# A change to a kernel

A Trainium2 kernel in raw Bass. Each change is traced through the code before it is run; then its result is given, and at the end why.

## The inputs

From the reference program:

~~~python
D_MODEL = 1024
BATCH = 1
SEQ = 512
DEPTH = 1
HEAD_DIM = 64
ROPE_DIM = HEAD_DIM // 4
ROPE_THETA = 500000.0
DIFF_HEADS = 4
DIFF_V_DIM = 2 * HEAD_DIM
NSA_HEADS = 8
NSA_KV_HEADS = 2
NSA_GROUP = NSA_HEADS // NSA_KV_HEADS
N_BRANCH = 3
CMP_BLOCK = 32
CMP_STRIDE = 16
CMP_HIDDEN = 4 * HEAD_DIM
SEL_BLOCK = 64
SEL_TOP_N = 16
WINDOW = 512
D_FF = 2816
Q_BLOCK = 128
SEL_Q_CHUNK = 64
MIX_WIDTH = DIFF_HEADS * DIFF_V_DIM + NSA_HEADS * HEAD_DIM
IN_SIZES = (DIFF_HEADS * 2 * HEAD_DIM, DIFF_HEADS * 2 * HEAD_DIM, DIFF_HEADS * DIFF_V_DIM,
            NSA_HEADS * HEAD_DIM) + (NSA_KV_HEADS * HEAD_DIM,) * 6 + (NSA_HEADS * N_BRANCH,)
IN_WIDTH = sum(IN_SIZES)
EPS = 1e-6
NEG_INF = -1e30
FORCE_SCORE = 1e9
DEPTH_2 = 2
N_MEM = 256
MIX_WIDTH_2 = D_MODEL
MEM_HEADS = 4
MEM_WIDTH = MEM_HEADS * HEAD_DIM
MAIN_WIDTH = MIX_WIDTH_2 - MEM_WIDTH
SB_HEADS = MAIN_WIDTH // HEAD_DIM
CONV_WIDTH = 3
D_FF_2 = -(-8 * D_MODEL // (3 * 256)) * 256
N_A_LAYERS = DEPTH_2 // 2
def setup_inputs(seed=0):
    out = dict(first_inputs(seed))
    for name, value in second_inputs(seed + 1).items():
        if name != "x":
            out[name + "_2"] = value
    return out
def setup_inputs(seed=0):
    import zlib
    import numpy as np
    out = dict(_drawn_inputs(seed))
    spreads = {}
    factors = {'lambda_k1': 8.0,
     'lambda_q2': 8.0,
     'cmp_pe_k': 8.0,
     'mix_norm_2': 3.147,
     'kv_norm_2': 37.273,
     'ffn_norm_2': 4.401,
     'mem_norm_2': 8.0,
     'final_norm_2': 8.23}
    for name, (base, spread) in spreads.items():
        noise = np.random.default_rng([zlib.crc32(name.encode()), seed]).standard_normal(out[name].shape)
        drawn = base * np.exp(spread * noise) if base else spread * noise
        out[name] = jnp.asarray(drawn.astype(out[name].dtype))
    for name, factor in factors.items():
        out[name] = (out[name] * factor).astype(out[name].dtype)
    return out
~~~

## The kernel

This version passes the check below. Parts that the changes do not touch are left out, as marked.

~~~python
from contextlib import ExitStack
import numpy as np
import concourse.bass as bass
from concourse import mybir
P = 128
S = 512
NT = S // P
D = 1024
KC = D // P
FF = 2816
FC = FF // P
M = 256
DH = 64
# ... lines 14 to 16 left out
NCMP = 31
# ... lines 18 to 20 left out
RING = 4
# ... lines 22 to 26 left out
U0 = {}
_u = 0
for _name, _n in PARTS:
    U0[_name] = _u
# ... lines 31 to 42 left out
K_ONE, K_NEG, K_TRI, K_ID, K_COS, K_SIN, K_ROW = 0, 128, 256, 384, 512, 1024, 1536
NCONST = K_ROW + 32
B_ID, B_CAUSAL, B_STRICT, B_CMP = 0, 128, 256, 384
# ... lines 46 to 49 left out
NIDX, SQ0, ADD0 = {}, {}, {}
_q = _a = 0
for _i, (_name, _n) in enumerate(NORMS):
    NIDX[_name], SQ0[_name], ADD0[_name] = _i, _q, _a
    _q += _n
    _a += max(_n - 1, 0)
PROJ = {
# ... lines 57 to 69 left out
    if part not in MEM_BESIDE or slot < 4:
# ... lines 71 to 78 left out
    return slots.index(slot) if slot in slots else None
OUT_ORDER = {"out1": tuple(range(KC)), "outA": (0, 1, 2, 3, 4, 6, 7, 5), "outB": (6, 7, 0, 1, 2, 3, 4, 5)}
# ... lines 81 to 83 left out
JOBS = {}
_t = _f = _tf = _rf = 0
for _part, _units in PROJ.items():
    JOBS[_part] = []
# ... lines 88 to 98 left out
        elif _kind in ROTARY:
# ... lines 100 to 107 left out
XN = {n: i for i, n in enumerate(
# ... lines 109 to 148 left out
    for part in ("mix1", "mixA", "mixB"):
# ... lines 150 to 162 left out
EVENTS = {part: attention_events(qs) for part, qs in ATT.items()}
QUADS = [x for part in ("mix1", "mixA", "mixB") for x in ATT[part]]
SUB_AT = 6
TILE_END = {t: n for n, t in enumerate(t for t, x in enumerate(ATT["mix1"]) if x["end"] and t >= 4)}
# ... lines 167 to 173 stand in the diff
LAG_T = 4
SB_AHEAD = 4
LAG_V = 6
SBANKS = 6
def program(nc, xT, memT, wstream, small, consts, constsb, out):
    F, R, BF = mybir.dt.float32, mybir.dt.float32r, mybir.dt.bfloat16
    ALU, ACT, AX = mybir.AluOpType, mybir.ActivationFunctionType, mybir.AxisListType
    ctx = ExitStack()
    with ctx:
        def sb(name, shape, dt=F):
            return ctx.enter_context(nc.sbuf_tensor(name, shape, dt))
        def sem(name):
            return ctx.enter_context(nc.semaphore(name))
        X = sb("X", [P, KC, S])
        XH = sb("XH", [P, KC, S], R)
        XL = sb("XL", [P, KC, S], R)
        W = sb("WORK", [P, FC, S])
        RAW = sb("RAW", [P, RING, D])
        WH = sb("WH", [P, RING, KC, P], R)
        WL = sb("WL", [P, RING, KC, P], R)
        HH = sb("HH", [P, 2, S], R)
        HL = sb("HL", [P, 2, S], R)
        RSTD = sb("RSTD", [P, S])
        LNV = sb("LNV", [P, S])
        SQ = sb("SQ", [P, 2, S])
        TMP = sb("TMP", [P, 2, S])
        Y0 = sb("Y0", [P, S])
# ... lines 201 to 203 left out
        PT = sb("PT", [P, 2, S])
        CST = sb("CST", [P, NCONST])
        CSB = sb("CSB", [P, NCONSTB], BF)
        SM = sb("SM", [P, NSMALL])
        MK = sb("MK", [P, 2, 2, M])
        MV = sb("MV", [P, 2, 2, M])
# ... lines 210 to 212 left out
        GATE = sb("GATE", [P, NT, 24])
        LAM = sb("LAM", [P, 8])
        HID = sb("HID", [P, 2, 2, 2 * NCMP])
# ... lines 216 to 218 left out
        RSTDM = sb("RSTDM", [P, M])
        LT = sb("LT", [P, 2, S])
        PS = ctx.enter_context(nc.psum_tensor("PS", [P, 8, S], F))
        Q = W
        V_DIFF = W[:, 14:18, :]
        V_SEL = W[:, 18, :].rearrange("p (t c) -> p t c", t=NT)
        V_WIN = W[:, 19, :].rearrange("p (t c) -> p t c", t=NT)
        V_SB = W[:, 14:20, :].rearrange("p a b -> p (a b)").rearrange("p (t c) -> p t c", t=NT)
        ASLOT = [PB[:, 2, :], PB[:, 3, :], W[:, 20, :], W[:, 21, :]]
        LSLOT = [PB[:, 0, :], PB[:, 1, :], LT[:, 0, :], LT[:, 1, :]]
        ESLOT = [PT[:, 0, :], PT[:, 1, :], TMP[:, 0, :], TMP[:, 1, :]]
        PSLOT = [PB[:, m, :] for m in range(4)] + [W[:, 20, :], W[:, 21, :], Y0[:, :], ACC[:, :]]
        Z = W[:, 16:20, :].rearrange("p a b -> p (a b)").rearrange("p (t c) -> p t c", t=2)[:, :, 0:S + 2]
        BH = HH[:, :, :].rearrange("p a b -> p (a b)")[:, 0:16 * 2 * NCMP].rearrange("p (l n) -> p l n", l=16)
        BL = HL[:, :, :].rearrange("p a b -> p (a b)")[:, 0:16 * 2 * NCMP].rearrange("p (l n) -> p l n", l=16)
        BT = PT[:, :, :].rearrange("p a b -> p (a b)")[:, 0:16 * 2 * NCMP]
        ONES, NEGS, TRI = CST[:, K_ONE:K_ONE + P], CST[:, K_NEG:K_NEG + P], CST[:, K_TRI:K_TRI + P]
        IDF = CST[:, K_ID:K_ID + P]
        COS, SIN = CST[:, K_COS:K_COS + S], CST[:, K_SIN:K_SIN + S]
        MEM_IN = W[:, 0:4, :].rearrange("p a b -> p (a b)")
# ... lines 239 to 245 stand in the diff
            if stage.startswith("mem"):
                c, r = 4 + k // 2, slice((k % 2) * M, (k % 2 + 1) * M)
                return XH[:, c, r], XL[:, c, r]
            return XH[:, k, 0:cols], XL[:, k, 0:cols]
        def gain(name, k):
            return SM[:, GCOL[name] + k:GCOL[name] + k + 1]
# ... lines 252 to 255 left out
        xd_ready, xp_ready = sem("xd_ready"), sem("xp_ready")
        y_copied = sem("y_copied")
# ... lines 258 to 263 left out
        unit_done = sem("unit_done")
        sq_ready = sem("sq_ready")
        sq_added = sem("sq_added")
        ssq_done = sem("ssq_done")
        ln_done = sem("ln_done")
        rstd_ready = sem("rstd_ready")
        sub_ready = sem("sub_ready")
        xh_ready = sem("xh_ready")
        xn_ready = sem("xn_ready")
# ... lines 273 to 275 left out
        gu_free = sem("gu_free")
        h_ready = sem("h_ready")
        hk_hi = sem("hk_hi")
        hk_ready = sem("hk_ready")
# ... lines 280 to 285 stand in the diff
        rotated = [sem(f"rotated{i}") for i in range(2)]
        turned = sem("turned")
        roped = sem("roped")
        qk_done = sem("qk_done")
# ... lines 290 to 312 left out
        def sb_cols(t, width):
            at = (t // 8 % 2) * (P, 2 * P, 0, 0)[t % 8 // 2]
            return slice(at, at + width)
        SBSTEPS = [(2 * c + r, j) for c in range(6) for j in range(NT - 1, -1, -1) for r in range(2)]
# ... lines 317 to 324 stand in the diff
            own = X_ON_DVE[part]
            a = sum(len(X_ON_DVE[p]) for p in POSTS[:POSTS.index(part)])
            if k in own:
                eng.wait_ge(xd_ready, a + own.index(k) + 1)
            else:
                eng.wait_ge(xp_ready, KC * POSTS.index(part) - a + k + 1 - sum(n < k for n in own))
        def mem_piece(k):
            return MEM_IN[:, k * M:(k + 1) * M]
# ... lines 333 to 363 left out
        def _(pool):
            def split_unit(v, i=None):
                s = v % RING
                pool.wait_ge(hi_done, v + 1 if i is None else i * RING + (v + 1))
                pool.tensor_tensor(WL[:, s, :, :].rearrange("p a b -> p (a b)"), RAW[:, s, :],
                                   WH[:, s, :, :].rearrange("p a b -> p (a b)").bitcast(F),
                                   ALU.subtract).then_inc(split_ready, 1)
            def split_units(a, b):
                v = a
                while v < b and v % RING:
                    split_unit(v)
                    v += 1
                turns = (b - v) // RING
                if turns:
                    with pool.Fori(0, turns) as i:
                        for s in range(RING):
# ... lines 380 to 395 stand in the diff
                    pool.wait_ge(sb_hi, t + 1)
# ... lines 397 to 414 stand in the diff
            split_units(U0["outB"] + RING, NLOAD)
        @block.scalar
        def _(act):
            def round_unit(v, i=None):
# ... lines 419 to 423 left out
                else:
                    act.wait_ge(loaded[(v // 2) % LOADS], n if i is None else i * 16 + n)
                act.activation(WH[:, v % RING, :, :].rearrange("p a b -> p (a b)"), RAW[:, v % RING, :],
                               ACT.Copy).then_inc(hi_done, 1)
            def unit(u, i=None):
                act.wait_ge(unit_done, u + 1 if i is None else i * RING + (u + 1))
            def tables():
                act.preload_act_table_set("natural_log_exp_and_others")
            def round_x(src, gain_name, ready, chunks=range(KC)):
                for k in chunks:
                    ready(k)
                    act.activation(split_x(gain_name, k)[0], src(k), ACT.Copy, scale=gain(gain_name, k)
                                   ).then_inc(xh_ready, 1)
            def squares(name, src, n, ready=None, after=None):
                for k in range(n):
                    if ready:
                        ready(k)
                    if k >= 2:
                        act.wait_ge(sq_added, ADD0[name] + max(k - 2, 1))
                    act.activation(SQ[:, k % 2, :], src(k), ACT.Square).then_inc(sq_ready, 1)
                    if after:
                        after(k)
            def rstd(name, n, bank, dst=None, cols=S):
                act.wait_ge(ssq_done, NIDX[name] + 1)
                ln = LNV[:, :] if dst is None else dst
                act.activation(ln, PS[:, bank, 0:cols], ACT.Ln, bias=EPSB[:, 0:1],
                               scale=1.0 / (n * P)).then_inc(ln_done, 1)
                act.wait_ge(ln_done, NIDX[name] + 1)
# ... lines 452 to 458 stand in the diff
                    act.dma_start(MEM_IN, memT).then_inc(mem_in, 16)
                elif 2 <= n < 6:
                    act.wait_ge(mem_in, 16 * (l + 1))
                    for k in (2 * n - 4, 2 * n - 3):
                        act.activation(split_x("mem", k)[0], mem_piece(k), ACT.Copy, scale=gain("mem", k)
                                       ).then_inc(xh_ready, 1)
                elif n == 6 and l == 0:
                    act.activation(MEM_SQ, MEM_IN, ACT.Square).then_inc(mem_sq, 1)
            def pre_norm(name, ready, before_last=None, chunks=range(KC), middle=None, late=None):
                def x(k):
                    return X[:, k, :]
                def wait(k):
                    if k == KC - 1 and before_last:
                        before_last()
                    ready(k)
                round_x(x, name, wait, chunks)
                if middle:
                    middle()
                squares(name, x, KC)
# ... lines 478 to 517 stand in the diff
                    if n < KC - 1:
                        act.wait_ge(xh_used, (KC - 1) * XH_USERS.index(part) + n + 1)
                    else:
                        refill(part, 1, KC - 1)
                    act.wait_ge(x_ready, KC * XU[stage] + k + 1)
                return ready
            def gate_up(l):
                u0 = U0[f"gu{l}"]
                def step(f, slot, i=None):
                    u = u0 + 2 * f
                    unit(u, i)
                    round_unit(u + RING, i)
                    n = FC * l + f + 1
                    act.wait_ge(g_scaled, n if i is None else i * 2 + n)
                    if f >= 2:
                        act.wait_ge(h_ready, n - 2 if i is None else i * 2 + (n - 2))
                    act.activation(SQ[:, slot, :], TMP[:, slot, :], ACT.Silu).then_inc(silu_done, 1)
# ... lines 535 to 541 left out
                for k in range(2):
                    act.wait_ge(h_ready, FC * l + k + 1)
                    act.activation(HH[:, k, :], W[:, k, :], ACT.Copy).then_inc(hk_hi, 1)
                step(FC - 2, 0)
                step(FC - 1, 1)
            def down(l):
# ... lines 548 to 566 left out
            def refill(part, n, off=0):
                for u in range(U0[part] + off, U0[part] + off + n):
                    unit(u)
                    round_unit(u + RING)
            def exps(y):
                for j in range(2 if y["kind"] == "diff" else 1):
                    s, n, q = y["s"] + j, y["n"], y["p"] // 4
                    act.wait_ge(nmax_ready, s + 1)
                    if j:
                        dst = TMP[:, y["m"] % 2, 0:n]
                        if y["p"] >= 2:
                            act.wait_ge(p_ready, y["p"] - 1)
                    else:
                        dst = PSLOT[4 * (q % 2) + y["m"]][:, 0:n]
# ... lines 581 to 629 left out
            def turn(x):
                act.wait_ge(flipped, x["c"])
                src = PS[:, flip_bank(x), :].rearrange("p (t c) -> p t c", t=NT)
                j = x["j"]
                func = ACT.Copy
                if x["kind"] == "mv":
                    dst, src = MV[:, j // 2, :, (j % 2) * P:(j % 2 + 1) * P], src[:, 0:2, :]
                elif x["kind"] == "dv":
                    dst = V_DIFF[:, :, j * P:(j + 1) * P]
                elif x["kind"] == "vs":
                    dst = V_SEL
                elif x["kind"] == "vw":
                    dst = V_WIN
                elif x["kind"] == "sv":
                    dst = V_SB[:, :, j * P:(j + 1) * P]
                else:
                    dst, src, func = GATE[:, :, :], src[:, :, 0:24], ACT.Sigmoid
                act.activation(dst, src, func).then_inc(turned, 1)
# ... lines 648 to 669 left out
            def project(part):
                jobs = JOBS[part]
# ... lines 672 to 708 left out
            def next_input(part, closed):
# ... lines 710 to 715 left out
                for k in chunks:
                    if k < KC - 1:
                        act.wait_ge(xh_used, (KC - 1) * XH_USERS.index(part) + k + 1)
                    if part == "projB":
                        act.activation(XH[:, k, :], X[:, k, :], ACT.Copy, scale=gain("kv", k)).then_inc(xh_ready, 1)
                    else:
# ... lines 722 to 725 left out
                        act.activation(XH[:, k, :], W[:, k, :], ACT.Copy).then_inc(xh_ready, 1)
# ... lines 727 to 732 left out
            round_x(lambda k: X[:, k, :], "ff1_pre", x_loaded, range(2))
            round_unit(1)
            pre_norm("ff1_pre", x_loaded, chunks=range(2, KC), middle=lambda: (round_unit(2), round_unit(3)))
            act.wait_ge(lam_sum, 1)
            act.activation(LAM[:, 2:4], PS[:, 6, 0:2], ACT.Exp).then_inc(lam_exp, 1)
            act.activation(SUMS[:, :, :].rearrange("p a b -> p (a b)"), CST[:, K_NEG:K_NEG + 2 * P],
                           ACT.Copy).then_inc(sums_ready, 1)
# ... lines 740 to 748 stand in the diff
            act.activation(KCT[:, 0:NCMP], PS[:, 6, 0:NCMP], ACT.Copy).then_inc(cmp_taken, 1)
            act.activation(VC[0:NCMP, :], PS[0:NCMP, 7, 0:P], ACT.Copy).then_inc(cmp_taken, 1)
            attention("mix1")
            split_tile(NT - 1)
            post_norm("mix_post", "out1")
            pre_norm("ff2_pre", x_normed("out1"))
# ... lines 755 to 763 stand in the diff
            pre_norm("ffnA", xh_left("outA", "mixA"))
            gate_up(2)
            down(2)
            tables()
            pre_norm("mixB", x_updated("ffnA"), lambda: refill("down2", 2, FC - 2))
# ... lines 769 to 782 left out
            round_o(OUT_ORDER["outB"], lambda k: act.wait_ge(sb_o, k + 1) if k < 6 else
# ... lines 784 to 793 left out
        def _(pe):
            def three(o, wh, wl, xh, xl, start, stop):
                pe.matmul(o, wh, xh, start=start, stop=False)
                pe.matmul(o, wh, xl, start=False, stop=False)
                return pe.matmul(o, wl, xh, start=False, stop=stop)
            def have(u, i=None):
                pe.wait_ge(split_ready, u + 1 if i is None else i * RING + (u + 1))
            def features(u, bank, stage, cols=S, first=False, i=None, release=False):
                have(u, i)
                for k in range(KC):
                    if first:
                        pe.wait_ge(xn_ready, KC * XN[stage] + k + 1)
                    mm = three(PS[:, bank, 0:cols], WH[:, u % RING, k, :], WL[:, u % RING, k, :],
                               *split_x(stage, k, cols), k == 0, k == KC - 1)
# ... lines 808 to 814 stand in the diff
                    if k == 0 or n == 0:
                        if (u, bank) == units[0] and not alone:
                            for v, _ in units:
                                have(v)
                        elif alone:
# ... lines 820 to 825 stand in the diff
                               *split_x(stage, k), k == 0, k == KC - 1)
# ... lines 827 to 852 stand in the diff
                    pe.wait_ge(sq_ready, SQ0[name] + 1)
                    src = SQ[:, 0, :]
                else:
                    pe.wait_ge(sq_added, ADD0[name] + KC - 1)
                    src = ACC[:, :]
                pe.matmul(PS[:, bank, :], ONES, src, start=True, stop=True).then_inc(ssq_done, 1)
            def gate_up(l, stage):
                u0 = U0[f"gu{l}"]
                n = SIDE[stage]
                side_by_side([(u0 + j, j) for j in range(n)], stage, 2 if stage == "ff1" else 0)
                for j in range(n, 4):
                    if j == SSQ_AT[stage]:
# ... lines 865 to 867 left out
                        if l == 0:
                            pe.wait_ge(lam_prod, 1)
                            pe.matmul(PS[:, 6, 0:2], ONES, LAM[:, 0:2], start=True, stop=True).then_inc(lam_sum, 1)
# ... lines 871 to 878 left out
            def down(l):
                u0 = U0[f"down{l}"]
                def step(k, order=range(KC), i=None):
# ... lines 882 to 884 left out
                    pe.wait_ge(hk_ready, n if i is None else i * RING + n)
                    for c in order:
                        if k == 0 and c == 0:
                            pe.wait_ge(gu_free, FC * (l + 1))
                        mm = three(PS[:, c, :], WH[:, u % RING, c, :], WL[:, u % RING, c, :],
                                   HH[:, k % 2, :], HL[:, k % 2, :], k == 0, False)
                    mm.then_inc(unit_done, 1)
                step(0, (4, 5, 6, 7, 0, 1, 2, 3))
                step(1)
                with pe.Fori(0, (FC - 2) // RING - 1) as i:
                    for s in range(RING):
                        step(2 + s, i=i)
                for k in range(FC - RING, FC - 2):
# ... lines 898 to 918 stand in the diff
            def flip(x):
                f = x["f"]
                pe.wait_ge(taken, x["t"] + 1)
                if x["kind"] == "sv" and x["j"] < 2:
# ... lines 923 to 926 left out
                for t in range(2 if x["kind"] == "mv" else NT):
                    mm = pe.transpose(PS[:, flip_bank(x), t * P:(t + 1) * P], turned_in[:, t * P:(t + 1) * P], IDF)
                mm.then_inc(flipped, 1)
            def compress(x):
                kv, t, u = int(x["kind"] == "w1v"), x["j"], x["u"]
                have(u)
                if t == 0:
# ... lines 934 to 936 left out
                    else:
                        pe.wait_ge(rstd_ready, NIDX["mix_pre"] + 1)
                for n in range(4):
# ... lines 940 to 945 left out
                    mm = pe.matmul(o, BH[:, l, :], wl, start=False, stop=l == 15)
                mm.then_inc(unit_done, 1)
            def hidden_turned(kv):
                pe.wait_ge(hid_raw, kv + 1)
                for hc in range(2):
                    mm = pe.transpose(PS[:, 7, hc * DH:hc * DH + 2 * NCMP],
# ... lines 952 to 965 left out
            def sb_tail(t):
# ... lines 967 to 970 left out
                for n in range(NT - j):
                    col, width, m = n * P, w - n * P, SUMS[:, 1 if n == 0 else 0, :]
                    for part in (XH, XL):
                        mm = pe.matmul(bank[:, col:w], m, part[:, (t - 2 * n) % 8, sb_cols(t - 2 * n, width)], start=False,
                                       stop=n == NT - j - 1 and part is XL, skip_group_check=True)
                mm.then_inc(sb_tri, 1)
# ... lines 977 to 991 left out
            def project(part, stage, norm=None):
                jobs = JOBS[part]
                side = SIDE.get(stage, 1)
                mem = JOBS[MEM_BY[part]] if part in MEM_BY else None
# ... lines 996 to 1005 stand in the diff
                    if side > 1 and i < side:
                        pass
                    elif "n" not in x:
                        compress(x)
                    else:
                        if x["free"] > 0:
                            pe.wait_ge(taken, x["free"])
                        if x["after"]:
# ... lines 1014 to 1016 left out
                        if part == "kv" and i == len(jobs) - 1:
                            pe.wait_ge(taken, jobs[i - 2]["t"] + 1)
# ... lines 1019 to 1029 left out
                    if k is not None:
                        if k == 0:
                            pe.wait_ge(taken, jobs[3]["t"] + 1)
# ... lines 1033 to 1049 left out
            def two_scores(part, ys):
# ... lines 1051 to 1055 left out
                for y in ys:
# ... lines 1057 to 1066 left out
                    mm = pe.matmul(PS[:, score_bank(y), 0:n], Q[r, c, i * P:(i + 1) * P], k, start=True,
# ... lines 1068 to 1072 left out
                for y in ys:
                    i = y["tile"]
                    if kind == "cmp":
                        mm = pe.matmul(PS[:, y["s"] % 4, 0:n], IDB, CSB[:, B_CMP + 32 * i:B_CMP + 32 * i + n],
                                       start=False, stop=True)
                    else:
                        mm = pe.matmul(PS[:, y["s"] % 4, n - P:n], IDB, CSB[:, B_CAUSAL:B_CAUSAL + P],
# ... lines 1080 to 1092 left out
            def transposes(x, b):
# ... lines 1094 to 1096 left out
                for y in x["members"]:
# ... lines 1098 to 1104 left out
                    mm = pe.transpose(PS[0:kp, 4 + e % 2, n * P:(n + 1) * P], src[:, b * P:b * P + kp], IDF)
                mm.then_inc(tr_done, 1)
            def values(part, x, b):
# ... lines 1108 to 1123 left out
                for g in range(2):
# ... lines 1125 to 1134 left out
                    mm = pe.matmul(o, v, PT[0:kp, e % 2, g * w:(g + 1) * w], start=start, stop=stop,
# ... lines 1136 to 1160 left out
            def output(part, stage):
                order = OUT_ORDER[part]
                for units in ((0, 1), (2,), (3,), (4,), (5,), (6,), (7,)):
                    for j in units:
                        have(U0[part] + j)
                    for n, k in enumerate(order):
# ... lines 1167 to 1169 left out
                        for j in units:
                            u = U0[part] + j
                            mm = three(PS[:, j, :], WH[:, u % RING, k, :], WL[:, u % RING, k, :],
# ... lines 1173 to 1188 left out
            for g in range(NG):
                n = slice(g * NCMP, (g + 1) * NCMP)
                for hc in range(2):
                    mm = pe.matmul(PS[0:NCMP, 7, g * DH:(g + 1) * DH], HID[:, 1, hc, n], w2[:, 1, hc, :],
# ... lines 1193 to 1230 left out
        def _(dve):
# ... lines 1232 to 1236 left out
            def low(stage, name, k, src):
                dve.wait_ge(xh_ready, KC * XN[stage] + k + 1)
                hi, lo = split_x(stage, k)
                dve.scalar_tensor_tensor(lo, src, gain(name, k), hi.bitcast(F),
                                         ALU.mult, ALU.subtract).then_inc(xn_ready, 1)
            def add_squares(name, chunks=range(1, KC)):
                for k in chunks:
                    dve.wait_ge(sq_ready, SQ0[name] + k + 1)
                    if k >= 2:
                        dve.wait_ge(sq_added, ADD0[name] + k - 1)
                    dve.tensor_tensor(ACC[:, :], SQ[:, 0, :] if k == 1 else ACC[:, :],
                                      SQ[:, k % 2, :], ALU.add).then_inc(sq_added, 1)
# ... lines 1249 to 1278 left out
            def down(l):
# ... lines 1280 to 1289 left out
                for k in range(2 + 2 * turns, FC - 1):
# ... lines 1291 to 1293 left out
                    if l < 2 and 16 <= k < 20:
                        for m in (2 * k - 32, 2 * k - 31):
                            low(f"mem{l}", "mem", m, mem_piece(m))
                if l == 0:
                    dve.wait_ge(mem_sq, 1)
# ... lines 1299 to 1305 stand in the diff
                dve.wait_ge(rstd_ready, NIDX[name] + 1)
                n = KC * POSTS.index(part)
                for k in range(KC + 2):
# ... lines 1309 to 1321 stand in the diff
                            dve.tensor_tensor(X[:, k, :], X[:, k, :], TMP[:, k % 2, :],
# ... lines 1323 to 1336 stand in the diff
                    if k < KC:
                        y_wait(dve, part, k)
                        dve.tensor_tensor(X[:, k, :], X[:, k, :], PS[:, k, :], ALU.add).then_inc(x_ready, 1)
                    if k >= 1 and stage:
                        low(stage, nxt, k - 1, X[:, k - 1, :])
                    elif k >= 2:
                        add_squares(nxt, chunks=(k - 1,))
                if stage:
                    add_squares(nxt)
            def rope(x):
                f = x["f"]
                dst = W[:, {"dq": 0, "nq": 4, "dk": 8, "ks": 12, "kw": 13}[x["kind"]] + x["j"], :]
                if x["c"] >= 2:
                    dve.wait_ge(roped, x["c"] - 1)
                dve.tensor_tensor(TMP[:, 0, :], SQ[:, f % 2, :], COS, ALU.mult).then_inc(dve_chain, 1)
# ... lines 1352 to 1354 left out
                dve.tensor_tensor(dst, TMP[:, 0, :], TMP[:, 1, :], ALU.add).then_inc(roped, 1)
# ... lines 1356 to 1369 left out
            def conv_take(x, bank):
                c, rs = x["j"], RSTD[:, :]
                dst = {"cg": W[:, 12 + c % 2, :], "cu": TMP[:, 0, :], "cb": TMP[:, 1, :]}[x["kind"]]
# ... lines 1373 to 1435 left out
            def project(part, norm):
                dve.wait_ge(rstd_ready, NIDX[norm] + 1)
                jobs = JOBS[part]
                rs = RSTD[:, :]
                for i, x in enumerate(jobs + [dict(kind="end")]):
                    kind, j = x["kind"], x.get("j")
                    last = i == len(jobs) - 1
# ... lines 1443 to 1447 left out
                    if "t" in x:
# ... lines 1449 to 1463 left out
                        else:
                            dst = {"kc": lambda: W[:, 20, :],
# ... lines 1466 to 1500 left out
            def scale(y):
# ... lines 1502 to 1514 left out
            def take(x):
# ... lines 1516 to 1518 left out
                if x["kind"] in ("diff", "mem"):
                    dst = W[:, y["chunk"], :]
                else:
                    dst = W[:, 4:8, y["tile"] * P:(y["tile"] + 1) * P]
# ... lines 1523 to 1556 left out
            def finish_heads(t):
# ... lines 1558 to 1561 left out
                if 0 <= h < 4:
                    dve.wait_ge(rstd_ready, NIDX[f"sub{h}"] + 1)
                    chain(dve.scalar_tensor_tensor(W[:, h, :], W[:, h, :], SM[:, C_SUB:C_SUB + 1], RSTD[:, :],
                                                   ALU.mult, ALU.mult))
                    dve.tensor_scalar(W[:, h, :], W[:, h, :], 1.0 - LAMBDA_INIT, None,
                                      ALU.mult).then_inc(sub_ready, 1)
# ... lines 1568 to 1572 left out
            dve.tensor_tensor(LAM[:, 0:2], SM[:, C_LAM:C_LAM + 2], SM[:, C_LAM + 2:C_LAM + 4],
                              ALU.mult).then_inc(lam_prod, 1)
            for name in ("ff1_post", "ff2_post"):
                g = SM[:, GCOL[name]:GCOL[name] + KC]
                chain(dve.tensor_scalar(g, g, 0.5, None, ALU.mult))
            for k in range(KC):
                low("ff1", "ff1_pre", k, X[:, k, :])
            add_squares("ff1_pre")
            dve.wait_ge(consts_in, 32)
            dve.tensor_copy(CSB[:, :], CSB_IN).then_inc(masks_ready, 1)
            dve.wait_ge(masks_ready, 1)
            dve.wait_ge(lam_exp, 1)
            chain(dve.tensor_tensor(LAM[:, 4:5], LAM[:, 3:4], LAM[:, 2:3], ALU.subtract))
# ... lines 1586 to 1592 stand in the diff
            chain(dve.tensor_tensor(g0, g0, CST[:, K_ROW:K_ROW + 32].rearrange("p (t h) -> p t h", t=NT),
                                    ALU.mult))
            attention("mix1")
            low_tile(NT - 1)
# ... lines 1597 to 1603 stand in the diff
            low_o("outA", (5,))
            add_y("outA", "ffnA", "ffnA")
            gate_up(2)
            down(2)
# ... lines 1608 to 1612 left out
            low_o("outB", OUT_ORDER["outB"])
# ... lines 1614 to 1617 left out
            dve.wait_ge(rstd_ready, NIDX["final"] + 1)
            for k in range(KC):
                dve.scalar_tensor_tensor(W[:, k, :], X[:, k, :], gain("final", k), RSTD[:, :],
                                         ALU.mult, ALU.mult).then_inc(out_ready, 1)
PRE = ["ff1_pre", "ff2_pre", "ffnA", "ffnB"]
POSTS = ["down0", "out1", "down1"]
POSTS_MEM = ["mem0", "mem1"]
MEM_BY = {"proj1": "mem0", "projA": "mem1"}
# ... lines 1626 to 1660 left out
def kernel(**inputs):
# ... lines 1662 to 1673 left out
    proj1 = np.stack([blocks[k][j] for k, j in PROJ["proj1"]])
# ... lines 1675 to 1722 left out
~~~

## The check

Each version is built for the chip and then run in the instruction-level simulator with its race detector on. The run must end, and the outputs must be finite and agree with the reference within bounds. A version can fail by a data race, a semaphore race, a deadlock, NaN or inf, wrong values, a read of memory that it has not written, or a refusal by the build. The simulator fills memory that was never written with NaN and refuses most reads of bytes that still belong to an earlier tile.

## Change 1, to the kernel above

~~~diff
--- before.py
+++ after.py
@@ -167,7 +167,9 @@
 LAG_C = 2
 HID_TURN = [("kw", 0), ("nq", 2)]
 POOL_X_AT = 2
-X_ON_DVE = {"down0": (0, 2, 4, 6), "out1": (0,), "down1": (0, 2, 4, 6)}
+X_ON_DVE = {"down0": tuple(range(KC)), "out1": (0,), "down1": tuple(range(KC))}
+Y_ORDER = {"down0": (5, 6, 7, 0, 1, 2, 3, 4), "down1": (5, 6, 7, 0, 1, 2, 3, 4)}
+XBANK = (0, 1, 2, 3, 4, 7, 5, 6)
 LASTX = (0, 0, KC - 1, KC - 1)
 SIDE = {"ff1": 2, "proj1": 2, "ff2": 2, "projA": 2, "ffnA": 2, "projB": 2, "kv": 2, "ffnB": 2}
 SSQ_AT = {"ff1": 3, "proj1": 3, "ff2": 3, "projA": 3, "ffnA": 3, "projB": 3, "ffnB": 3}
@@ -239,7 +241,7 @@
         MEM_SQ = W[:, 4:8, :].rearrange("p a b -> p (a b)")
         MEM_ACC = W[:, 8, 0:M]
         MEM_V = [W[:, 5, j * M:(j + 1) * M] for j in range(2)]
-        YC = {k: W[:, 11 + k, :] for k in (1, 2, 3)}
+        YC = {k: W[:, 7 + k, :] for k in (5, 6, 7)}
         CSB_IN = W[:, 8:10, :].rearrange("p a b -> p (a b)")[:, 0:NCONSTB]
         IDB = CSB[:, B_ID:B_ID + P]
         def split_x(stage, k, cols=S):
@@ -280,6 +282,7 @@
         last_hi, last_ready = sem("last_hi"), sem("last_ready")
         y_done = sem("y_done")
         y0_done = sem("y0_done")
+        xc_done = sem("xc_done")
         y_scaled = sem("y_scaled")
         taken = sem("taken")
         flipped = sem("flipped")
@@ -317,8 +320,10 @@
         def y_wait(eng, part, k):
             if part.startswith("out"):
                 eng.wait_ge(unit_done, U0[part] + k + 1)
-            elif k < KC - 1:
-                eng.wait_ge(y_done, (KC - 1) * int(part[-1]) + k + 1)
+                return
+            n = Y_ORDER[part].index(k) if part in Y_ORDER else k
+            if n < KC - 1:
+                eng.wait_ge(y_done, (KC - 1) * int(part[-1]) + n + 1)
             else:
                 eng.wait_ge(unit_done, U0[part] + FC)
         def x_wait(eng, part, k):
@@ -380,16 +385,13 @@
                             split_unit(v + s, i)
                 for v in range(v + turns * RING, b):
                     split_unit(v)
-            def update_x(part, units=()):
-                units = list(units)
+            def update_x(part):
                 for k in range(KC):
                     if k in X_ON_DVE[part]:
                         continue
                     pool.wait_ge(y_scaled, KC * POSTS.index(part) + k + 1)
                     pool.tensor_tensor(X[:, k, :], X[:, k, :], TMP[:, k % 2, :],
                                        ALU.add).then_inc(xp_ready, 1)
-                    if units:
-                        split_unit(units.pop(0))
             def low_softplus(a, b):
                 for t, (h, j) in list(enumerate(SBSTEPS))[a:b]:
                     w = S - j * P
@@ -397,18 +399,9 @@
                     pool.tensor_tensor(XL[:, t % 8, sb_cols(t, w)], LSLOT[t % 4][:, 0:w],
                                        XH[:, t % 8, sb_cols(t, w)].bitcast(F),
                                        ALU.subtract).then_inc(sb_lo, 1)
-            first = 0
-            for part, mem in (("down0", "mem0"), ("out1", None), ("down1", "mem1")):
-                if mem:
-                    u = U0[mem] + RING
-                    split_units(first, u)
-                    update_x(part, (u, u + 1))
-                    first = u + 2
-                else:
-                    split_units(first, U0["gu1"] + POOL_X_AT)
-                    update_x(part)
-                    first = U0["gu1"] + POOL_X_AT
-            split_units(first, U0["outB"] + 2)
+            split_units(0, U0["gu1"] + POOL_X_AT)
+            update_x("out1")
+            split_units(U0["gu1"] + POOL_X_AT, U0["outB"] + 2)
             low_softplus(0, 8)
             split_units(U0["outB"] + 2, U0["outB"] + RING)
             low_softplus(8, len(SBSTEPS))
@@ -452,7 +445,7 @@
                 act.activation(RSTD[:, :] if dst is None else dst, ln, ACT.Exp,
                                scale=-0.5).then_inc(rstd_ready, 1)
             def rstd_mem():
-                rstd("mem", KC, 0, RSTDM[:, :], M)
+                rstd("mem", KC, 6, RSTDM[:, :], M)
             def mem_split(l, n):
                 if n == 0:
                     act.wait_ge(hk_ready, (FC - 1) * l + 8)
@@ -478,40 +471,50 @@
                 if late:
                     late()
                 rstd(name, KC, 7)
+            def pre_norm_mem(name, part, mem):
+                n = KC * POSTS_MEM.index(mem)
+                for k in range(KC):
+                    if k == 0:
+                        refill(mem, 1, 0)
+                    if k == 2:
+                        refill(mem, 1, 1)
+                    if k == 4:
+                        unit(U0[mem] + 3)
+                    x_wait(act, part, k)
+                    act.activation(XH[:, k, :], PS[:, XBANK[k], :], ACT.Copy, scale=gain(name, k)
+                                   ).then_inc(xh_ready, 1)
+                    act.activation(X[:, k, :], PS[:, XBANK[k], :], ACT.Copy).then_inc(xc_done, 1)
+                refill(mem, 2, 2)
+                squares(name, lambda k: X[:, k, :], KC, lambda k: act.wait_ge(xc_done, n + k + 1))
+                for y in JOBS[mem][2:]:
+                    turn(y)
+                rstd(name, KC, 7)
             def post_norm(name, part):
                 def ready(k):
-                    if part.startswith("out"):
-                        refill(part, 1, k)
+                    refill(part, 1, k)
                     if k == 0:
-                        act.wait_ge(y0_done, POSTS.index(part) + 1)
-                    elif part.startswith("down"):
-                        y_wait(act, part, k)
-                def after(k):
-                    if part.startswith("down") and k in YC:
-                        act.activation(YC[k], PS[:, k, :], ACT.Copy).then_inc(y_copied, 1)
-                squares(name, lambda k: PS[:, k, :] if k else Y0[:, :], KC, ready, after=after)
+                        act.wait_ge(y0_done, 1)
+                squares(name, lambda k: PS[:, k, :] if k else Y0[:, :], KC, ready)
+                rstd(name, KC, 0)
+            def post_norm_mem(name, part):
+                order = Y_ORDER[part]
+                def after(n):
+                    if order[n] in YC:
+                        act.activation(YC[order[n]], PS[:, order[n], :], ACT.Copy).then_inc(y_copied, 1)
+                squares(name, lambda n: PS[:, order[n], :], KC, lambda n: y_wait(act, part, order[n]), after)
                 if part == "down0":
                     rstd_mem()
-                if part.startswith("down"):
-                    refill(part, 1, FC - 2)
-                rstd(name, KC, 0)
-                if part.startswith("down"):
-                    refill(part, 1, FC - 1)
+                refill(part, 1, FC - 2)
+                rstd(name, KC, 7)
+                refill(part, 1, FC - 1)
             def round_o(chunks, ready):
                 for k in chunks:
                     ready(k)
                     act.activation(XH[:, k, :], W[:, k, :], ACT.Copy).then_inc(xh_ready, 1)
             def x_updated(stage):
                 return lambda k: act.wait_ge(x_ready, KC * XU[stage] + k + 1)
-            def x_normed(part, mem=None):
-                def ready(k):
-                    if mem and k == 2:
-                        refill(mem, 1, 0)
-                    if mem and k == 4:
-                        refill(mem, 1, 1)
-                        unit(U0[mem] + 3)
-                    x_wait(act, part, k)
-                return ready
+            def x_normed(part):
+                return lambda k: x_wait(act, part, k)
             def xh_left(part, stage):
                 def ready(k):
                     n = OUT_ORDER[part].index(k)
@@ -740,9 +743,8 @@
             gate_up(0)
             down(0)
             tables()
-            post_norm("ff1_post", "down0")
-            pre_norm("mix_pre", x_normed("down0", "mem0"), middle=lambda: refill("mem0", 2, 2),
-                     late=lambda: [turn(y) for y in JOBS["mem0"][2:]])
+            post_norm_mem("ff1_post", "down0")
+            pre_norm_mem("mix_pre", "down0", "mem0")
             project("proj1")
             tables()
             act.wait_ge(cmp_done, 1)
@@ -755,9 +757,8 @@
             gate_up(1)
             down(1)
             tables()
-            post_norm("ff2_post", "down1")
-            pre_norm("mixA", x_normed("down1", "mem1"), middle=lambda: refill("mem1", 2, 2),
-                     late=lambda: [turn(y) for y in JOBS["mem1"][2:]])
+            post_norm_mem("ff2_post", "down1")
+            pre_norm_mem("mixA", "down1", "mem1")
             project("projA")
             round_o((5,), lambda k: act.wait_ge(conv_done, k + 1))
             refill("outA", KC - 1)
@@ -808,7 +809,7 @@
                     if release and k < KC - 1:
                         mm.then_inc(xh_used, 1)
                 mm.then_inc(unit_done, 1)
-            def side_by_side(units, stage, alone=0, join=0):
+            def side_by_side(units, stage, alone=0, join=0, copied=None):
                 steps = [(k, units[0]) for k in range(alone)] + [(k, x) for x in units[1:] for k in range(alone)]
                 steps += [(k, x) for k in range(alone, KC) for x in units]
                 for n, (k, (u, bank)) in enumerate(steps):
@@ -820,6 +821,8 @@
                             have(u)
                     if k == 0 and join and (u, bank) == units[1]:
                         pe.wait_ge(taken, join)
+                    if k == 0 and copied is not None:
+                        pe.wait_ge(xc_done, copied + bank + 1)
                     if (u, bank) == units[0]:
                         pe.wait_ge(xn_ready, KC * XN[stage] + k + 1)
                     mm = three(PS[:, bank, :], WH[:, u % RING, k, :], WL[:, u % RING, k, :],
@@ -827,26 +830,26 @@
                     if k == KC - 1:
                         mm.then_inc(unit_done, 1)
             def mem_units(part, norm):
+                copied = 3 * POSTS_MEM.index(part)
                 if part == "mem0":
-                    pe.wait_ge(y0_done, 1)
+                    pe.wait_ge(y_copied, 2)
                     pe.wait_ge(mem_sum, 1)
-                    pe.matmul(PS[:, 0, 0:M], ONES, MEM_ACC, start=True, stop=True).then_inc(ssq_done, 1)
+                    pe.matmul(PS[:, 6, 0:M], ONES, MEM_ACC, start=True, stop=True).then_inc(ssq_done, 1)
                 for j, x in enumerate(JOBS[part]):
                     u = x["u"]
                     have(u)
                     if j == 0:
                         pe.wait_ge(xn_ready, KC * XN[part] + KC)
-                    if j < 3:
-                        pe.wait_ge(y_copied, 3 * POSTS_MEM.index(part) + j + 1)
-                    else:
-                        pe.wait_ge(taken, JOBS[part][0]["t"] + 1)
+                    if j % 2 == 0:
+                        pe.wait_ge(y_copied, copied + j // 2 + 1)
+                    if j == 2 and part == "mem0":
+                        pe.wait_ge(ln_done, NIDX["mem"] + 1)
                     for k in range(KC):
-                        mm = three(PS[:, 1 + j % 3, 0:M], WH[:, u % RING, k, :],
+                        mm = three(PS[:, 5 + j // 2, (j % 2) * M:(j % 2 + 1) * M], WH[:, u % RING, k, :],
                                    WL[:, u % RING, k, :], *split_x(part, k), k == 0, k == KC - 1)
                         if j == 0 and k == 3:
-                            if part == "mem0":
-                                pe.wait_ge(ln_done, NIDX["mem"] + 1)
-                            ssq(norm, 0)
+                            pe.wait_ge(y_copied, copied + 3)
+                            ssq(norm, 7)
                     mm.then_inc(unit_done, 1)
             def ssq(name, bank):
                 if name.startswith("sub"):
@@ -898,21 +901,23 @@
                     step(k)
                 for k in (FC - 2, FC - 1):
                     have(u0 + k)
+                order = Y_ORDER.get(f"down{l}", range(KC))
                 for c in range(KC + LAG_C):
-                    for k, bank in ((FC - 2, c), (FC - 1, c - LAG_C)):
-                        if not 0 <= bank < KC:
+                    for k, n in ((FC - 2, c), (FC - 1, c - LAG_C)):
+                        if not 0 <= n < KC:
                             continue
+                        bank = order[n]
                         if k == FC - 1:
-                            if bank == 0:
+                            if n == 0:
                                 pe.wait_ge(last_ready, l + 1)
                             hi, lo = XH[:, LASTX[l], :], XL[:, LASTX[l], :]
                         else:
-                            if bank == 0:
+                            if n == 0:
                                 pe.wait_ge(hk_ready, (FC - 1) * (l + 1))
                             hi, lo = HH[:, k % 2, :], HL[:, k % 2, :]
                         mm = three(PS[:, bank, :], WH[:, (u0 + k) % RING, bank, :],
                                    WL[:, (u0 + k) % RING, bank, :], hi, lo, False, k == FC - 1)
-                        if bank == KC - 1:
+                        if n == KC - 1:
                             mm.then_inc(unit_done, 1)
                         elif k == FC - 1:
                             mm.then_inc(y_done, 1)
@@ -996,10 +1001,12 @@
                 if side > 1:
                     if jobs[0]["free"] > 0:
                         pe.wait_ge(taken, jobs[0]["free"])
-                    join = mem[3]["t"] + 1 if mem else max(jobs[1]["free"], 0)
+                    join = 0 if mem else max(jobs[1]["free"], 0)
+                    copied = KC * POSTS_MEM.index(MEM_BY[part]) if mem else None
                     side_by_side([(x["u"], x["bank"]) for x in jobs[:side]], stage,
-                                 3 if mem else 2 if join else 0, join)
+                                 3 if mem else 2 if join else 0, join, copied)
                 if mem:
+                    pe.wait_ge(xc_done, copied + KC)
                     for y in mem[2:]:
                         flip(y)
                 for i, x in enumerate(jobs):
@@ -1299,7 +1306,7 @@
                     chain(dve.tensor_tensor(MEM_SQ[:, 0:4 * M], MEM_SQ[:, 0:4 * M], MEM_SQ[:, 4 * M:8 * M], ALU.add))
                     chain(dve.tensor_tensor(MEM_SQ[:, 0:2 * M], MEM_SQ[:, 0:2 * M], MEM_SQ[:, 2 * M:4 * M], ALU.add))
                     dve.tensor_tensor(MEM_ACC, MEM_SQ[:, 0:M], MEM_SQ[:, M:2 * M], ALU.add).then_inc(mem_sum, 1)
-            def post(name, part, stage, nxt, mem=None):
+            def post(name, part, stage, nxt):
                 y_wait(dve, part, 0)
                 dve.tensor_copy(Y0[:, :], PS[:, 0, :]).then_inc(y0_done, 1)
                 add_squares(name)
@@ -1309,13 +1316,7 @@
                     if k < KC:
                         if k >= 2:
                             x_wait(dve, part, k - 2)
-                        y = PS[:, k, :]
-                        if k == 0:
-                            y = Y0[:, :]
-                        elif mem and k in YC:
-                            dve.wait_ge(y_copied, 3 * POSTS_MEM.index(mem) + k)
-                            y = YC[k]
-                        dve.scalar_tensor_tensor(TMP[:, k % 2, :], y, gain(name, k),
+                        dve.scalar_tensor_tensor(TMP[:, k % 2, :], PS[:, k, :] if k else Y0[:, :], gain(name, k),
                                                  RSTD[:, :], ALU.mult, ALU.mult).then_inc(y_scaled, 1)
                         if k in X_ON_DVE[part]:
                             dve.wait_ge(y_scaled, n + k + 1)
@@ -1323,14 +1324,32 @@
                                               ALU.add).then_inc(xd_ready, 1)
                     if k >= 2:
                         low(stage, nxt, k - 2, X[:, k - 2, :])
-                    if mem and 1 <= k <= 4:
-                        take_mem(JOBS[mem][k - 1], k - 1)
                 add_squares(nxt)
-            def take_mem(x, j):
+            def post_mem(name, part, stage, nxt, mem):
+                add_squares(name)
+                dve.wait_ge(rstd_ready, NIDX[name] + 1)
+                n = KC * POSTS.index(part)
+                for k in range(KC + 1):
+                    if k < KC:
+                        y, bank = PS[:, k, :], PS[:, XBANK[k], :]
+                        if k in YC:
+                            dve.wait_ge(y_copied, 3 * POSTS_MEM.index(mem) + k - 4)
+                            y = YC[k]
+                        dve.scalar_tensor_tensor(bank, y, gain(name, k), RSTD[:, :],
+                                                 ALU.mult, ALU.mult).then_inc(y_scaled, 1)
+                        dve.wait_ge(y_scaled, n + k + 1)
+                        dve.tensor_tensor(bank, X[:, k, :], bank, ALU.add).then_inc(xd_ready, 1)
+                    if k >= 1:
+                        low(stage, nxt, k - 1, PS[:, XBANK[k - 1], :])
+                    if k in (2, 4):
+                        for j in (k - 2, k - 1):
+                            take_mem(JOBS[mem][j], j, JOBS[mem][k - 1])
+                add_squares(nxt)
+            def take_mem(x, j, last):
                 dve.wait_ge(rstd_ready, NIDX["mem"] + 1)
-                dve.wait_ge(unit_done, x["u"] + 1)
+                dve.wait_ge(unit_done, last["u"] + 1)
                 dst = MK[:, x["j"] // 2, x["j"] % 2, :] if x["kind"] == "mk" else MEM_V[x["j"] % 2]
-                dve.tensor_tensor(dst, RSTDM[:, :], PS[:, 1 + j % 3, 0:M],
+                dve.tensor_tensor(dst, RSTDM[:, :], PS[:, 5 + j // 2, (j % 2) * M:(j % 2 + 1) * M],
                                   ALU.mult).then_inc(taken, 1)
             def add_y(part, stage, nxt):
                 for k in range(KC + 1):
@@ -1586,7 +1605,7 @@
             chain(dve.tensor_scalar(LAM[:, 6:7], LAM[:, 4:5], LAMBDA_INIT, None, ALU.subtract))
             gate_up(0)
             down(0)
-            post("ff1_post", "down0", "proj1", "mix_pre", "mem0")
+            post_mem("ff1_post", "down0", "proj1", "mix_pre", "mem0")
             project("proj1", "mix_pre")
             dve.wait_ge(turned, FLIPS[JOBS["proj1"][8]["f"]]["c"])
             g0 = GATE[:, :, :].rearrange("p t (h b) -> p t h b", b=3)[:, :, :, 0]
@@ -1597,7 +1616,7 @@
             post("mix_post", "out1", "ff2", "ff2_pre")
             gate_up(1)
             down(1)
-            post("ff2_post", "down1", "projA", "mixA", "mem1")
+            post_mem("ff2_post", "down1", "projA", "mixA", "mem1")
             for s in range(2):
                 chain(dve.memset(Z[:, s, 0:2], 0.0))
             project("projA", "mixA")
~~~

### Trace

1. Hunks in order.
- Constants: `X_ON_DVE` becomes all eight chunks for down0 and down1; `Y_ORDER` (5,6,7,0..4) and `XBANK` (0,1,2,3,4,7,5,6) are new.
- `YC` maps banks 5, 6, 7 to W chunks 12, 13, 14.
- `xc_done` is a new semaphore; `y_wait` indexes through `Y_ORDER`.
- Pool: `update_x` runs for out1 only; the splits become two long runs.
- ACT: `rstd_mem` reads bank 6; `pre_norm_mem` and `post_norm_mem` are new; `post_norm` serves out1 only.
- PE: `side_by_side` gains `copied`; `mem_units` uses banks 5 and 6, with ssq in 7; the last two `down` steps run in `Y_ORDER`; `project` waits on `xc_done`.
- DVE: `post_mem` updates X inside PSUM; `take_mem` reads half banks.

2. Order and counts in `down`. For c=0 to 9, n=0 is bank 5 and n=7 is bank 4. Unit FC-1 increments `y_done` for n=0..6 and `unit_done` at n=7. `y_wait` for bank 5 of down0 asks for 1, for bank 3 asks for 7, and for bank 4 asks for `unit_done` U0+FC. For down1, bank 5 asks for 7+0+1=8. These agree. down2 and down3 fall back to `range(KC)` and to `n = k`. The hk and last waits moved to n==0, the first bank touched.

3. `y0_done` loses the down0 and down1 increments, so out1 now makes the value 1 and `post_norm` waits for 1. The wait in `mem_units` was replaced. Some PE output lines are left out, so an unseen wait for 2 cannot be excluded. The printed ssq waits for all `sq_added`, which already follows Y0, so no such wait is needed there.

4. `x_wait` values. down0: xd 0+k+1. out1: a=8, k=0 asks for xd 9; k=1 asks for xp 8-8+2-1=1; k=7 asks for 7. Pool increments xp seven times for out1, waiting on `y_scaled` 8+k+1, and `post_mem` still gives 8 `y_scaled` increments for down0. down1: a=9, so xd 10 to 17. All match.

5. Evacuation. ACT runs Square on bank 5, copies YC[5], then does 6 and 7, giving `y_copied` 1, 2, 3. PE in mem0 waits for 2 before writing the mem sum in bank 6, and unit 0 waits for 1 before bank 5. ssq into bank 7 waits for 3, and through `sq_added` for every square. Unit j=2 enters bank 6 after `y_copied` 2 and, in mem0, after `ln_done` of mem, so ACT's Ln has left bank 6. In mem1 the base is 3: 4, 5, 6. Units 0 and 1 share bank 5 on disjoint columns; unit 0 is closed before unit 1's start clears the bits, so nothing is lost.

6. Is there a cycle? ACT: squares, `rstd_mem` (needs PE's first mem matmul, which needs only `y_copied` 2 and `mem_sum`), refill FC-2, `rstd` bank 7 (needs unit 0 through k=3), refill FC-1, which supplies mem unit 3. Units 0 and 1 come from the refills of FC-4 and FC-3, whose lines in `down` are left out and unchanged. Then k=0 waits for unit 0, k=2 for unit 1, k=4 for unit 3. PE's four units no longer wait for DVE's `taken`, so they finish by themselves. Pool only follows `hi_done` until gu1+2. No cycle appears.

7. XH. Mem inputs live in XH chunks 4 to 7; ACT writes chunk 4 only after `unit(U0[mem] + 3)`. Chunk 0 held the last hidden chunk, already consumed when down ended. XL follows `xh_ready`.

8. DVE `post_mem`, by trips. k=0: scale bank 0 in place, wait `y_scaled` n+1, add X into bank 0, xd 1. k=2: scale and add bank 2, `low` of bank 1, then take units 0 and 1 from bank 5 after unit 1 is done, so PE is not in that bank. k=4: units 2 and 3 from bank 6 after unit 3. k=5: YC[5] into bank 7, whose ssq ACT has read before `rstd_ready`. k=6: bank 5, taken at k=2. k=7: bank 6, taken at k=4. k=8: `low` of bank 6. Writes to PSUM are fp32; each operation has at most one PSUM tensor input. Operands are legal.

9. YC chunks 12 to 14 are the same W chunks as before; the hidden values in W were copied to HH or XH before `down` ended. MEM_V in chunk 5 is written after MEM_SQ was folded.

10. ACT's X copy. `x_wait` follows DVE's read of X[k], so the overwrite is ordered; squares wait `xc_done` n+k+1 on the same engine. Later readers of X follow through `sq_ready`.

11. ACT against DVE on one bank. ACT issues the XH copy (incrementing `xh_ready`) and then a second read, `act.activation(X[:, k, :], PS[:, XBANK[k], :]`. `low` needs only `xh_ready`, so DVE may read bank XBANK[k] while ACT reads it too. Both are reads of identical values, so no value race exists. But the Trainium skill's PSUM page says ScalarE-read with VectorE-read on one bank × quadrant raises a collision on silicon. Nothing orders the two. Whether this simulator counts two reads as a bank conflict is not settled by the printed text; an address-based race check needs a write.

12. PE's reuse of X banks. The first two project units wait `xc_done` copied+bank+1. Their bank numbers are in left-out lines; the old join on mem[3], which sat in bank 1, suggests 0 and 1. Unit 0 runs k=0..2 alone, waiting `xn_ready` up to 3, before unit 1 starts, so `low` of chunks 0 and 1 is past both banks. Before the flips PE waits `xc_done` copied+8 and has met `xn_ready` 8, so every bank is free of ACT and DVE. The later ssq in bank 7 follows.

13. Is there a new cycle through the flips? ACT makes all eight X copies before it waits in `turn`; PE's flips need those and `taken`. DVE's takes precede its final `low`. It closes.

14. Weighing. Counts, slots and write orderings hold. The riskiest new access is DVE's write of chunks 6 and 7 into banks 5 and 6, closed by `dve.wait_ge(unit_done, last["u"] + 1)` and the takes at k=2 and k=4. The remaining doubt is the double read of step 11, which would show as a bank conflict if reads count. The forecast is a pass with that reservation.

Verdict before the run: it passes the check (chance of passing: 62 in 100).

### Result

The version failed with a data race.

~~~text
PsumBankConflict: PSUM bank conflict (core 0): DVE READ(PS) and the earlier Activation READ(PS) both use PSUM bank 0, partitions 0-31, and nothing orders them: the earlier instruction is Activation instruction #162 and engine DVE is only synchronized with Activation instructions through #161.
Prior Instruction I-617 : ACT Activation out=[dt.float32@X_set:[[4096, 128], [1, 512]]] in=[dt.float32@PS_set:[[4096, 128], [1, 512]], 0, 1, 0] func=ActivationFunctionType.Copy  update:S[xc_done]++1
Current Instruction I-9841 : DVE TensorScalarPtr wait:S[xh_ready]>=17 out=[dt.float32r@XL_set:[[4096, 128], [1, 512]]] in=[dt.float32@PS_set:[[4096, 128], [1, 512]], dt.float32@SM_set+24:[[415, 128], [1, 1]], dt.float32@XH_set:[[4096, 128], [1, 512]]] op0=AluOpType.mult reverse0=False op1=AluOpType.subtract reverse1=False apply_transpose=False is_tensor_scalar_addr=False is_scalar_tensor_tensor=True is_tensor_tensor_scan=False negate_second_output=False  update:S[xn_ready]++1
~~~

## Trying a fix

Step 11 found this pair: I-617, Activation #162, is the `xc_done` copy from bank 0. I-9841 is `low`, whose `xh_ready` >= 17 covers only #161. `low` must await the same chunk's `xc_done`; one wait in `post_mem` covers both memory stages.

~~~diff
--- before.py
+++ after.py
@@ -1341,4 +1341,5 @@
                         dve.tensor_tensor(bank, X[:, k, :], bank, ALU.add).then_inc(xd_ready, 1)
                     if k >= 1:
+                        dve.wait_ge(xc_done, KC * POSTS_MEM.index(mem) + k)
                         low(stage, nxt, k - 1, PS[:, XBANK[k - 1], :])
                     if k in (2, 4):
~~~

The wait asks for 1 to 8 in the first memory stage and 9 to 16 in the second, so both ACT reads precede each `low`. ACT's copy needs only DVE's earlier addition of that chunk, so no cycle appears. The remaining risk is a second bank conflict or a count in left-out project lines that this early failure hid; a pass is likelier than not. Chance of passing: 77 in 100.

The patched version passed the check.

The pass confirms that the missing order was the fault and shows no second one; the patched version was not run on a chip. The patch cures it, giving up the overlap of `low` with ACT's second read. The forecast's "needs only DVE's earlier addition" is false: ACT also passes `unit` waits, as in `unit(U0[mem] + 3)`, though these make no cycle. Issuing ACT's X copy before its XH copy is another place to mend, untested.

## Why change 1 failed

The Trainium skill's PSUM page decides it: two engines on one bank × quadrant at once collide, reads against reads included. Before the change `low` read `X[:, k - 2, :]` from SBUF, so no bank was shared. A chip is exposed too: by that page an overlap raises `PSUM_COLLISION` and colliding readers mostly get wrong data. Whether these two overlap on a given run is a matter of timing (not run).

The trace in hindsight. Step 11 found the exact pair and then let it go: "an address-based race check needs a write". That premise was assumed. Its "so no value race exists" is false for a chip too: colliding reads can return wrong data even where neither side writes. The check's printed fault list does not name a bank conflict, but the PSUM page cited in the same step says ScalarE-read with VectorE-read on one bank × quadrant raises the error. "Nothing orders the two" was already written there, so step 14 should have forecast a failure by a data race.

Step 14's claim that orderings hold covers writes alone, and it names banks 5 and 6 as the riskiest access although step 11's place was worse.

The counts in steps 2, 4, 5 and 12 stand on recount. The trace named no second fault, and the patched version showed none.

To carry over. When a change moves an operand from SBUF into PSUM, list every access to each bank × quadrant by TensorE, ScalarE and VectorE. Require an order, by one semaphore or a chain of them, between any two accesses on different engines, reads against reads included. An increment on an engine's first read does not cover its second.
